# A change to a kernel

A Trainium2 kernel in raw Bass. Each change is traced through the code before it is run; then its result is given, and at the end why.

## The inputs

From the reference program:

~~~python
D_MODEL = 1024
BATCH = 1
SEQ = 128
DEPTH = 2
DEC_BATCH = 1
DEC_SEQ = 1024
PAST_LEN = 128
GRID_W = 64
EPS = 1e-6
CHUNK = 64
Q_BLOCK = 128
MLA_HEADS = 4
Q_LORA = 256
KV_LORA = 128
NOPE_DIM = 64
ROPE_DIM = 32
MLA_V_DIM = 64
ROPE_BASE = 10000.0
MLA_SCALE = (NOPE_DIM + ROPE_DIM) ** -0.5
GLA_HEADS = 4
GLA_DK = 64
GLA_DV = 64
GLA_GATE_RANK = 16
GLA_TAU = 16.0
GDN_HEADS = 8
GDN_DK = 64
GDN_DV = 64
CONV_W = 3
N_EXPERTS = 16
EXPERT_FF = 1024
EC_CAPACITY = 2
MLA_W = MLA_HEADS * MLA_V_DIM
GLA_QK = GLA_HEADS * GLA_DK
GLA_W = GLA_HEADS * GLA_DV
GDN_QK = GDN_HEADS * GDN_DK
GDN_W = GDN_HEADS * GDN_DV
MIX_W = MLA_W + GLA_W + GDN_W
IN_SIZES = (Q_LORA, KV_LORA, ROPE_DIM,
            GLA_QK, GLA_QK, GLA_W, 2 * GLA_GATE_RANK, GLA_W,
            GDN_QK, GDN_QK, GDN_W, GDN_W, 2 * GDN_HEADS, 2 * GDN_HEADS)
IN_DIM = sum(IN_SIZES)
kernel_name = 'hybrid_mla_gla_gdn_ec_flow_step'
~~~

The reference program's inputs, by name, type and shape:

~~~text
x_prompt: float32 [1, 128, 1024]
x_sample: float32 [1, 1024, 1024]
cache_ckv: float32 [1, 2, 128, 128]
cache_krope: float32 [1, 2, 128, 32]
state_gla: float32 [1, 2, 2, 4, 64, 64]
state_gdn: float32 [1, 2, 2, 8, 64, 64]
c: float32 [1, 1024]
c_ctx: float32 [1024]
w_in: float32 [2, 1024, 3552]
mla_q_norm: float32 [2, 256]
mla_wq_b: float32 [2, 256, 384]
mla_kv_norm: float32 [2, 128]
mla_wkv_b: float32 [2, 128, 512]
gla_wg: float32 [2, 2, 16, 256]
gla_bg: float32 [2, 2, 256]
gla_out_norm: float32 [2, 64]
gdn_conv: float32 [2, 3, 1536]
gdn_a_log: float32 [2, 2, 8]
gdn_dt_bias: float32 [2, 2, 8]
gdn_out_norm: float32 [2, 64]
w_out: float32 [2, 1024, 1024]
w_mod: float32 [2, 1024, 6144]
b_mod: float32 [2, 6144]
sandwich_norms: float32 [2, 4, 1024]
w_router: float32 [2, 1024, 16]
w_e1: float32 [2, 16, 1024, 1024]
w_e3: float32 [2, 16, 1024, 1024]
w_e2: float32 [2, 16, 1024, 1024]
~~~

## The kernel

This version passes the check below. Parts that the changes do not touch are left out, as marked.

~~~python
from contextlib import ExitStack, contextmanager
import numpy as np
import concourse.bass as bass
from concourse import mybir
F32 = mybir.dt.float32
I32 = mybir.dt.int32
U32 = mybir.dt.uint32
ALU = mybir.AluOpType
ACT = mybir.ActivationFunctionType
AX = mybir.AxisListType
P = 128
D = 1024
# ... lines 13 to 21 left out
H_MLA, NOPE, ROPE, VD = 4, 64, 32, 64
# ... lines 23 to 26 left out
H_GLA, GK = 4, 64
RANK = 16
TAU = 16.0
H_GDN = 8
# ... lines 31 to 36 left out
E_N = 16
# ... lines 38 to 58 left out
    def sb(self, name, shape, dt=F32):
        return self.ctx.enter_context(self.nc.sbuf_tensor(f"{self.name}_{name}", shape, dt))
    def ps(self, name, shape, dt=F32):
        return self.ctx.enter_context(self.nc.psum_tensor(f"{self.name}_{name}", shape, dt))
    def sem(self, name):
        s = self.ctx.enter_context(self.nc.semaphore(f"{self.name}_{name}"))
        self.sems.append(s)
        if not name.endswith("_steps"):
            self.nc.gpsimd.sem_inc(s, 1)
        return s
# ... lines 69 to 74 left out
        st = Stage(nc, name, ctx)
# ... lines 76 to 83 left out
        self.base, self.n = base, 0
# ... lines 85 to 109 left out
def modulation(nc, T, B, l):
    NB = 512
    with stage(nc, "mod") as st:
# ... lines 113 to 125 left out
        with st.block() as block:
            @block.sync
            def _(sp):
# ... lines 129 to 142 left out
                for c in range(2):
                    for i, j in enumerate((0, 1, 3, 4)):
                        sp.dma_start(colT[:, c, i, :], T["mod"][c, j * D:(j + 1) * D].rearrange("(k p) -> p k", p=P)).then_inc(table_in, 16)
                    for i, j in enumerate((2, 5)):
                        sp.dma_start(B.gate[:, i, c, :], T["mod"][c, j * D:(j + 1) * D].partition_broadcast(P)).then_inc(table_in, 16)
# ... lines 148 to 165 left out
            def _(dve):
                own, step = step_sem, Steps()
                dve.wait_ge(exp_done, 2)
                dve.tensor_scalar(e[:], e[:], 1.0, None, ALU.add).then_inc(own, step())
# ... lines 170 to 173 left out
                for n in range(12):
                    dve.wait_ge(prod_done, n + 2)
                    c = slice(n * NB, (n + 1) * NB)
                    dve.tensor_tensor(row[:, c], acc[0:2, n % 2, :], bias[:, c], ALU.add).then_inc(row_done[n % 2], 1)
                dve.wait_ge(table_in, 16 * 16 + 1)
                for c in range(2):
                    for i in range(2):
                        dve.scalar_tensor_tensor(B.scale[:, c, i, :], colT[:, c, 2 * i + 1, :], 1.0, gainT[:, i, :], ALU.add, ALU.mult).then_inc(own, step())
                        dve.tensor_copy(B.shift[:, c, i, :], colT[:, c, 2 * i, :]).then_inc(own, step())
                        dve.tensor_tensor(B.gate[:, i, c, :], B.gate[:, i, c, :], gain[:, i, :], ALU.mult).then_inc(own, step())
                dve.wait_ge(own, step.n)
def input_norm(nc, T, B, l, xmT):
    with stage(nc, "norm") as st:
# ... lines 187 to 192 left out
        with st.block() as block:
# ... lines 194 to 209 left out
            def _(dve):
                own, step = dve_steps, Steps()
                def body(t, c):
# ... lines 213 to 215 left out
                    for k in range(KD):
                        dve.tensor_scalar(xmT[:, k, bass.ds(t * P, P)], tr[:, k, :], B.scale[:, c, 0, k:k + 1],
                                               B.shift[:, c, 0, k:k + 1], ALU.mult, ALU.add).then_inc(own, step())
# ... lines 219 to 225 left out
            def _(pe):
                with pe.Fori(0, TILES) as t:
                    pe.wait_ge(xhat_done, t + 2)
                    for k in range(KD):
                        mm = pe.transpose(tr[:, k, :], xhat[:, k * P:(k + 1) * P], B.ident)
# ... lines 231 to 290 left out
def rotate(own, step, dve, out, x, cos, sin, tmp):
# ... lines 292 to 297 left out
    dve.tensor_tensor(out[..., 0::2], tmp[0], tmp[1], ALU.subtract).then_inc(own, step())
    dve.tensor_tensor(out[..., 1::2], tmp[2], tmp[3], ALU.add).then_inc(own, step())
# ... lines 300 to 304 left out
def latent_keys(nc, T, B, l, keysT, values):
    with stage(nc, "keys") as st:
# ... lines 307 to 325 left out
        with st.block() as block:
# ... lines 327 to 363 left out
            def _(pe):
                pe.wait_ge(w_in, 33)
                def body(s, kind):
                    op = Turns(s * 3)
                    pe.wait_ge(to_pe, op.next())
                    pe.transpose(tr[:, 0:P], ckv[:], B.ident).then_inc(from_pe, 1)
# ... lines 370 to 372 left out
                    for h in range(H_MLA):
                        mm = pe.transpose(trk[:, h, :], ka[:, h, :], B.ident)
# ... lines 375 to 377 left out
            def _(dve):
# ... lines 379 to 385 left out
                def body(s, kind):
                    pr = Turns(s * 3)
                    dve.wait_ge(rs_done, s + 2)
                    if kind == "prompt":
                        pass
# ... lines 391 to 420 left out
def attend(nc, T, B, l, keysT, values, prompt):
# ... lines 422 to 424 left out
    with stage(nc, "attp" if prompt else "atts") as st:
# ... lines 426 to 440 left out
        score, turned = st.ps("score", [P, 1536]), st.ps("turned", [P, 1536])
# ... lines 442 to 459 left out
        with st.block() as block:
# ... lines 461 to 503 left out
            def _(pe):
                pe.wait_ge(w_in, 33)
                def turn_latent(i):
                    pe.wait_ge(q_in, i * 16 + 17)
                    pe.wait_ge(q_ready, i * 3 + 1)
                    for k in range(2):
                        mm = pe.transpose(misc[:, k * P:(k + 1) * P], qin[:, k * P:(k + 1) * P], B.ident)
# ... lines 511 to 516 left out
                def turn_queries(i):
                    pe.wait_ge(q_ready, i * 3 + 3)
                    for h in range(H_MLA):
                        mm = pe.transpose(misc[:, h * P:(h + 1) * P], qa[:, h, :], B.ident)
# ... lines 521 to 524 left out
                def body(i, s):
# ... lines 526 to 533 left out
                    for h in range(H_MLA):
# ... lines 535 to 540 left out
                        for k in range(NK):
                            mm = pe.transpose(turned[:, k * P:(k + 1) * P], prob[:, h % 2, k * P:(k + 1) * P], B.ident)
# ... lines 543 to 550 left out
            def _(dve):
# ... lines 552 to 579 left out
                def body(i, s):
# ... lines 581 to 592 left out
                    for h in range(H_MLA):
# ... lines 594 to 598 left out
                        dve.tensor_copy(probT[:, h % 2, :], turned[:, 0:W]).then_inc(probT_done, 1)
# ... lines 600 to 609 left out
def scan_inputs(nc, T, B, l):
    CW = 3 * DQ
    GB, GL = 2 * H_GDN, 2 * GQ
    with stage(nc, "gate") as st:
# ... lines 614 to 639 left out
        with st.block() as block:
            @block.sync
            def _(sp):
# ... lines 643 to 657 left out
                for t in range(TILES):
                    s, R = t % 2, slice(t * P, (t + 1) * P)
# ... lines 660 to 670 left out
            def _(pe):
                pe.wait_ge(w_in, 81)
                def body(t, s, i):
                    pe.wait_ge(t_in, t * 80 + 81)
                    for d in range(2):
                        mm = pe.transpose(ptr[0:RANK, d, :], lr[:, s, d, :], B.ident)
# ... lines 677 to 683 left out
            def _(pool):
                own, step = psem, Steps()
                pool.wait_ge(w_in, 81)
                def body(t, s, i):
# ... lines 688 to 692 left out
                    pool.tensor_tensor(tmp[:, s], taps[:, s, 0, :], taps[:, s, 2, :], ALU.add).then_inc(mixed, 1)
# ... lines 694 to 726 left out
            def _(dve):
                own, step = dsem, Steps()
                dve.wait_ge(w_in, 81)
                def gate_logits(t, s):
                    dve.wait_ge(t_in, t * 80 + 81)
                    x = ba[:, s, GB:]
                    dve.tensor_tensor(x, x, dt[:], ALU.add).then_inc(own, step())
# ... lines 734 to 739 left out
                    dve.tensor_tensor(logit[:], pl[:], bg[:], ALU.add).then_inc(own, step())
# ... lines 741 to 743 left out
                    dve.tensor_tensor(y[:, s], y[:, s], tmp[:, s], ALU.add).then_inc(conv_done, 1)
                def gate_values(t, s):
                    dve.wait_ge(ln_done, t + 2)
                    x = ba[:, s, GB:]
                    dve.scalar_tensor_tensor(eb[:, 1, :], x, 0.0, eb[:, 1, :], ALU.max, ALU.add).then_inc(own, step())
                    dve.tensor_scalar(eb[:, 0, :], eb[:, 0, :], 1.0, None, ALU.add).then_inc(own, step())
                    dve.wait_ge(own, step.n)
                    dve.scalar_tensor_tensor(gates[:, s, GB:], eb[:, 1, :], -1.0, alog[:], ALU.mult, ALU.mult).then_inc(own, step())
                    dve.reciprocal(gates[:, s, 0:GB], eb[:, 0, :]).then_inc(own, step())
                    dve.wait_ge(lnl_done, t + 2)
                    dve.scalar_tensor_tensor(la[:, s], logit[:], 0.0, absl[:], ALU.min, ALU.subtract).then_inc(own, step())
                    dve.wait_ge(own, step.n)
                    dve.tensor_scalar(la[:, s], la[:, s], 1.0 / TAU, None, ALU.mult).then_inc(gates_ready, 1)
                def head_norms(t, s):
                    dve.wait_ge(sq_done, t + 2)
                    dve.tensor_reduce(ss[:], sq[:].rearrange("p (h e) -> p h e", e=GK), AX.X, ALU.add).then_inc(ss_done, 1)
                    dve.wait_ge(rs_done, t + 2)
                    dve.tensor_scalar(ss[:, 0:H_GDN], ss[:, 0:H_GDN], float(GK) ** -0.5, None, ALU.mult).then_inc(own, step())
                    dve.wait_ge(own, step.n)
                    qk = y[:, s, 0:2 * DQ].rearrange("p (h e) -> p h e", e=GK)
                    dve.tensor_tensor(qk, qk, ss[:].unsqueeze(2).to_broadcast([P, 2 * H_GDN, GK]), ALU.mult).then_inc(own, step())
                    dve.wait_ge(own, step.n)
                    dve.sem_inc(ready, 1)
                def body(t, s, i):
                    dve.wait_ge(stored[s], i * 48 + 1)
                    gate_logits(t, s)
                    gate_values(t, s)
                    head_norms(t, s)
                    dve.sem_clear(own)
# ... lines 773 to 778 stand in the diff
    N = 1 if prompt else TILES - 1
    H, G = H_GDN, H_GLA
    with stage(nc, "scanp" if prompt else "scans") as st:
        both = lambda name, shape: [st.sb(f"{name}{d}", shape) for d in range(2)]
# ... lines 783 to 805 stand in the diff
        mid_col = [B.midcols[:, 0:2], B.midcols[:, 2:4]]
        kd, qdl, vd = [qkv[d][:, 1] for d in range(2)], [qkv[d][:, 0] for d in range(2)], [qkv[d][:, 2] for d in range(2)]
        def heads(ap, n, w):
            return ap.unsqueeze(2).to_broadcast([ap.shape[0], n, w])
        def over(ap, n):
# ... lines 811 to 816 stand in the diff
                    for slot in slots:
                        for d in range(2):
                            part(d, 0, slot)
                settle()
                return
            def side(d, t, tail, head):
                for slot in range(SLOTS):
                    levels(d, t, slot)
                    other = tail if slot < TAIL else head
                    if other is not None:
                        others(1 - d, other, slot)
            for slot in range(TAIL, SLOTS):
                others(0, 0, slot)
            side(0, 0, None, 0)
            side(1, 0, 0, 1)
            settle()
            with eng.Fori(1, N - 1) as t:
                side(0, t, t - 1, t)
                side(1, t, t, t + 1)
                settle()
            side(0, N - 1, N - 2, N - 1)
            side(1, N - 1, N - 1, None)
            for slot in range(TAIL):
                others(1, N - 1, slot)
            settle()
        with st.block() as block:
            @block.sync
            def _(sp):
                if not prompt:
                    for d in range(2):
                        sp.dma_start(s_d[d][:], T["state_gdn"][0, l, d].rearrange("h k v -> k h v")).then_inc(s_in[d], 16)
                        sp.dma_start(s_g[d][:], T["state_gla"][0, l, d].rearrange("h k v -> k h v")).then_inc(s_in[d], 16)
# ... lines 849 to 861 left out
                def load_gdn(d, at):
                    R = bass.ds(at[0], P)
                    for dst, src in ((qkv[d][:].rearrange("p a h e -> p (a h e)"), T["qkv"][R, :]),
                                     (gate[d][:, 0:H], T["gates"][R, d * H:(d + 1) * H]),
                                     (gate[d][:, H:], T["gates"][R, 2 * H + d * H:2 * H + (d + 1) * H])):
# ... lines 867 to 872 left out
                if prompt:
                    for d in range(2):
                        sp.wait_ge(fdve[d], DVE_N + 1)
                        store(d, (0, 1))
                        sp.dma_start(T["new_gdn"][0, l, d].rearrange("h k v -> k h v"), s_d[d][:]).then_inc(stored[d], 16)
                        sp.dma_start(T["new_gla"][0, l, d].rearrange("h k v -> k h v"), s_g[d][:]).then_inc(stored[d], 16)
                        sp.wait_ge(stored[d], 49)
                else:
                    for d in range(2):
                        sp.wait_ge(fdve[d], 5)
                        load_gla(d, rows(d, 1))
                    def body(t, last):
                        now = [rows(d, t) for d in range(2)]
                        after = [None if last else rows(d, t + 1) for d in range(2)]
                        second = [None if last or isinstance(t, int) and t + 2 >= N else rows(d, t + 2) for d in range(2)]
                        for d in range(2):
                            sp.wait_ge(fdve[d], t * DVE_N + DVE_N + 1)
                            store(d, now[d])
                            if after[d]:
                                load_gdn(d, after[d])
                            if second[d]:
                                sp.wait_ge(fdve[d], t * DVE_N + DVE_N + 5)
                                load_gla(d, second[d])
                    with sp.Fori(0, N - 2) as t:
                        body(t, False)
                    body(N - 2, False)
                    body(N - 1, True)
                    for d in range(2):
                        sp.wait_ge(stored[d], 16 * N + 1)
            @block.tensor
            def _(pe):
                def levels(d, t, slot):
                    v = slot // 2
                    for g in range(2):
                        if slot % 2 == 0:
                            if v == 0:
                                pe.wait_ge(fdve[d], t * DVE_N + 7)
                            else:
# ... lines 911 to 924 stand in the diff
                        pe.wait_ge(gla_in[d], t * 32 + 33)
                        pe.wait_ge(fdve[d], t * DVE_N + 1)
                        pe.matmul(pY[d][:, 0:2, :], anchored[d], gla_la[d][:], start=True, stop=True)
                        for h in range(G):
                            mm = pe.matmul(pX[d][0:GK, 0, 2 * h:2 * h + 2], gla_la[d][:, h * GK:(h + 1) * GK], mid_col[d], start=True, stop=True)
                        mm.then_inc(fpe[d], 1)
                    if slot == 5:
                        pe.wait_ge(fdve[d], t * DVE_N + 3)
                        pe.sem_inc(passed, 1)
                        for h in range(G):
                            pe.transpose(pX[d][0:GK, h, :], qd[d][:, h, :], B.ident)
                            mm = pe.transpose(pX[d][0:GK, G + h, :], ki[d][:, h, :], B.ident)
                        mm.then_inc(fpe[d], 1)
                    if slot == 6:
                        pe.wait_ge(fact[d], t * ACT_N + 4)
                        for h in range(G):
                            mm = pe.matmul(pY[d][:, h, :], gT[d][:, G + h, :], gT[d][:, h, :], start=True, stop=True)
                        mm.then_inc(fpe[d], 1)
                    if slot == 7:
                        pe.wait_ge(fdve[d], t * DVE_N + 4)
                        for h in range(G):
                            pe.matmul(bank(pX[d], 0)[:, h, :], gA[d][:, h, :], gla[d][:, 2, h, :], start=True, stop=False)
                            pe.matmul(bank(pX[d], 0)[:, h, :], gT[d][:, h, :], s_m[d][:, h, :], start=False, stop=True)
                        for h in range(G):
                            mm = pe.matmul(bank(pX[d], 1)[0:GK, h, :], ki[d][:, h, :], gla[d][:, 2, h, :], start=True, stop=True)
                        mm.then_inc(fpe[d], 1)
                    if slot == 8:
                        pe.wait_ge(gdn_in[d], t * 48 + 49)
                        pe.wait_ge(fdve[d], t * DVE_N + 5)
                        la = gate[d][:, H:]
                        pe.matmul(pY[d][:, 0, 0:H], cum[d], la, start=True, stop=True)
                        pe.matmul(pY[d][:, 0, H:2 * H], B.ones[:], la, start=True, stop=True)
                        for h in range(H):
                            mm = pe.matmul(pX[d][:, h, :], la[:, h:h + 1].to_broadcast([P, P]), cum[d], start=True, stop=True)
                        mm.then_inc(fpe[d], 1)
                    if slot == 9:
                        pe.wait_ge(fdve[d], t * DVE_N + 6)
                        pe.sem_inc(passed, 1)
                        for h in range(H):
                            mm = pe.transpose(pY[d][0:GK, h, :], kd[d][:, h, :], B.ident)
                        mm.then_inc(fpe[d], 1)
                        for h in range(H):
                            mm = pe.transpose(pX[d][0:GK, h, :], qdl[d][:, h, :], B.ident)
                        mm.then_inc(fpe[d], 1)
                    if slot == 10:
                        pe.wait_ge(fact[d], t * ACT_N + 8)
                        for h in range(H):
                            pe.matmul(pX[d][:, h, :], kT[d][:, h, :], kT[d][:, h, :], start=True, stop=True)
                            mm = pe.matmul(pY[d][:, h, :], kT[d][:, h, :], qT[d][:, h, :], start=True, stop=True)
                        mm.then_inc(fpe[d], 1)
# ... lines 975 to 980 stand in the diff
                        mm.then_inc(fpe[d], 1)
                    if slot == 1:
                        pe.wait_ge(fact[d], t * ACT_N + 9)
                        for h in range(H):
                            pe.matmul(bank(pY[d], 0)[:, h, :], TT[d][:, h, :], Rv[d][:, h, :], start=True, stop=False)
                            mm = pe.matmul(bank(pY[d], 0)[:, h, :], nwT[d][:, h, :], s_d[d][:, h, :], start=False, stop=True)
                        mm.then_inc(fpe[d], 1)
                    if slot == 2:
                        pe.wait_ge(fdve[d], t * DVE_N + 8)
                        for h in range(H):
                            pe.matmul(bank(pX[d], 0)[:, h, :], qT[d][:, h, :], s_d[d][:, h, :], start=True, stop=True)
                            pe.matmul(bank(pX[d], 1)[:, h, :], A[d][:, h, :], VN[d][:, h, :], start=True, stop=True)
                            mm = pe.matmul(bank(pY[d], 1)[0:GK, h, :], kend[d][:, h, :], VN[d][:, h, :], start=True, stop=True)
                        mm.then_inc(fpe[d], 1)
                chunks(pe, levels, others, lambda: None)
            @block.scalar
# ... lines 997 to 1003 stand in the diff
                        y = pY[d][:, 0:2, :].rearrange("p a c -> p (a c)")
                        act.activation(E[d][:].rearrange("p h e -> p (h e)"), y, ACT.Exp).then_inc(own, step())
                        act.activation(Ei[d][:].rearrange("p h e -> p (h e)"), y, ACT.Exp, scale=-1.0).then_inc(fact[d], 1)
                        act.wait_ge(fdve[d], t * DVE_N + 2)
                        act.activation(emid[d][:], mid[d][:], ACT.Exp).then_inc(fact[d], 1)
                    if slot == 5:
                        act.wait_ge(fpe[d], t * PE_N + 3)
                        act.activation(gT[d], pX[d][0:GK], ACT.Copy).then_inc(fact[d], 1)
                    if slot == 9:
                        act.wait_ge(fdve[d], t * DVE_N + 6)
                        act.activation(eg[d][:], gg[d][:], ACT.Exp).then_inc(fact[d], 1)
                        act.activation(decay[d][:], decay[d][:], ACT.Exp).then_inc(fact[d], 1)
                        act.wait_ge(fpe[d], t * PE_N + 7)
                        act.activation(kT[d][:], pY[d][0:GK], ACT.Copy).then_inc(fact[d], 1)
                        act.wait_ge(fpe[d], t * PE_N + 8)
                        act.activation(qT[d][:], pX[d][0:GK], ACT.Copy).then_inc(fact[d], 1)
                    if slot == 0:
                        act.wait_ge(fpe[d], t * PE_N + 10)
                        act.activation(nwT[d][:], pX[d][0:GK], ACT.Copy, scale=-1.0).then_inc(fact[d], 1)
                def settle():
                    act.wait_ge(own, step.n)
                    act.sem_clear(own)
                    step.restart()
                chunks(act, levels, others, settle)
            @block.gpsimd
            def _(pool):
                def levels(d, t, slot):
                    if slot % 2 and slot < 10:
                        v = slot // 2 + 2
                        for g in range(2):
                            pool.wait_ge(z_made[d][g], t * LEVELS + v)
                        pool.tensor_tensor(ST[v % 2][d][:], S[d][:], over(B.masks[:, 5 + 7 * d + v, :], H), ALU.mult).then_inc(fpool[d], 1)
                    if slot == 11:
                        pool.tensor_tensor(kend[d][:], kd[d], heads(eg[d][:, 2, :], H, GK), ALU.mult)
                        pool.tensor_tensor(Rv[d][:], vd[d], heads(gate[d][:, 0:H], H, GK), ALU.mult)
                        pool.tensor_tensor(Rk[d][:], kd[d], heads(gg[d][:, 1, :], H, GK), ALU.mult).then_inc(fpool[d], 1)
                def others(d, t, slot):
                    if slot == 9:
                        pool.wait_ge(fact[d], t * ACT_N + 6)
                        pool.tensor_tensor(decay[d][:], decay[d][:], over(cum[d], H), ALU.mult).then_inc(fpool[d], 1)
                    if slot == 12:
                        pool.wait_ge(fdve[d], t * DVE_N + 7)
                        for v in range(2):
                            pool.tensor_tensor(ST[v][d][:], S[d][:], over(B.masks[:, 5 + 7 * d + v, :], H), ALU.mult).then_inc(fpool[d], 1)
                chunks(pool, levels, others, lambda: None)
            @block.vector
            def _(dve):
# ... lines 1051 to 1056 stand in the diff
                    else:
                        dve.wait_ge(s_in[d], 33)
                dve.wait_ge(own, step.n)
                dve.sem_clear(own)
                step.restart()
                def levels(d, t, slot):
                    v = slot // 2
                    for g in range(2):
# ... lines 1065 to 1080 stand in the diff
                        mg = pX[d][0:GK, 0, 0:2 * G].rearrange("p (h a) -> p h a", a=2)
                        dve.tensor_copy(mid[d][:, :, 0:2], mg).then_inc(own, step())
                        dve.wait_ge(own, step.n)
                        dve.tensor_tensor(mid[d][:, :, 2], mid[d][:, :, 1], mid[d][:, :, 0], ALU.subtract).then_inc(fdve[d], 1)
                    if slot == 4:
                        dve.wait_ge(fact[d], t * ACT_N + 2)
                        dve.scalar_tensor_tensor(qd[d][:], gla[d][:, 0], float(GK) ** -0.5, E[d][:], ALU.mult, ALU.mult).then_inc(own, step())
                        dve.tensor_tensor(ki[d][:], gla[d][:, 1], Ei[d][:], ALU.mult).then_inc(fdve[d], 1)
# ... lines 1089 to 1104 stand in the diff
                        dve.wait_ge(own, step.n)
                        dve.tensor_tensor(gg[d][:, 2, :], gg[d][:, 1, :], gg[d][:, 0, :], ALU.subtract).then_inc(own, step())
                        for h in range(H):
                            dve.tensor_scalar(decay[d][:, h, :], pX[d][:, h, :], gg[d][:, 0, h:h + 1], 0.0, ALU.subtract, ALU.min).then_inc(own, step())
                        dve.wait_ge(own, step.n)
                        dve.sem_inc(fdve[d], 1)
                    if slot == 10:
                        dve.wait_ge(fact[d], t * ACT_N + 5)
                        dve.tensor_tensor(gg[d][:, 1, :], eg[d][:, 0, :], gate[d][:, 0:H], ALU.mult).then_inc(own, step())
                        dve.wait_ge(own, step.n)
                    if slot == 10:
                        dve.wait_ge(fpe[d], t * PE_N + 9)
                        dve.wait_ge(fpool[d], t * POOL_N + 2)
                        dve.tensor_tensor(S[d][:], pX[d][:], decay[d][:], ALU.mult).then_inc(own, step())
                        dve.tensor_tensor(A[d][:], pY[d][:], decay[d][:], ALU.mult).then_inc(own, step())
                        dve.wait_ge(own, step.n)
                        dve.sem_inc(fdve[d], 1)
                    if slot == 1:
                        dve.wait_ge(fpe[d], t * PE_N + 11)
# ... lines 1124 to 1129 stand in the diff
                        dve.wait_ge(own, step.n)
                        dve.tensor_tensor(o, o, bank(pX[d], 1), ALU.add).then_inc(own, step())
                        dve.tensor_tensor(s_d[d][:], s_d[d][:], bank(pY[d], 1)[0:GK], ALU.add).then_inc(own, step())
                        dve.wait_ge(own, step.n)
                        dve.sem_inc(fdve[d], 1)
                def settle():
                    dve.wait_ge(own, step.n)
                    dve.sem_clear(own)
                    step.restart()
                chunks(dve, levels, others, settle)
def mixer_output(nc, T, B, l):
    W3 = 768
    NH = W3 // GK
    with stage(nc, "mixer") as st:
        wout = st.sb("wout", [P, KD, D])
        wr = st.sb("wr", [P, KD, E_N])
        gain = st.sb("gain", [P, 2, GK])
        o = st.sb("o", [P, D])
        ob, z = st.sb("ob", [P, W3]), st.sb("z", [P, W3])
        ss = st.sb("ss", [P, NH])
        rs = st.sb("rs", [P, 2])
        oT = st.sb("oT", [P, KD, P])
        sq = st.sb("sq", [P, D])
        branch = st.sb("branch", [P, D])
        xhat = st.sb("xhat", [P, 2, D])
        xT = st.sb("xT", [P, KD, P])
        mx, den = st.sb("mx", [P, 1]), st.sb("den", [P, 1])
# ... lines 1157 to 1178 left out
        with st.block() as block:
# ... lines 1180 to 1209 left out
            def _(act):
# ... lines 1211 to 1218 left out
                def turned(t):
                    act.wait_ge(o_turned, t + 2)
                    act.wait_ge(y_prod, t + 1)
                    act.activation(oT[:], tr[:], ACT.Copy).then_inc(oT_done, 1)
                for t in range(2):
                    rows(t)
                    turned(t)
# ... lines 1226 to 1228 left out
                def body(t, s):
# ... lines 1230 to 1245 left out
                    if ahead(t, 2):
                        turned(t + 2)
# ... lines 1248 to 1251 left out
            def _(pe):
                pe.wait_ge(w_in, 65)
                def turn(t):
                    pe.wait_ge(o_done, t + 2)
                    pe.wait_ge(oT_done, t + 1)
                    for k in range(KD):
                        mm = pe.transpose(tr[:, k, :], o[:, k * P:(k + 1) * P], B.ident)
# ... lines 1259 to 1269 left out
                def body(t, s):
# ... lines 1271 to 1273 left out
                    for k in range(KD):
                        mm = pe.transpose(xtr[:, k, :], xhat[:, s, k * P:(k + 1) * P], B.ident)
# ... lines 1276 to 1283 left out
                    pe.transpose(at[0:E_N + 2, 0:P], af[:], B.ident).then_inc(aff_turned, 1)
                turns(pe, body)
            @block.vector
            def _(dve):
# ... lines 1288 to 1290 left out
                def rows(t):
# ... lines 1292 to 1294 left out
                    dve.tensor_tensor(m, m, ob[:], ALU.add).then_inc(own, step())
# ... lines 1296 to 1298 left out
                    dve.tensor_reduce(ss[:], ob[:].rearrange("p (h e) -> p h e", e=GK), AX.X, ALU.add).then_inc(ss_done, 1)
# ... lines 1300 to 1312 left out
                def body(t, s):
                    c = 0 if isinstance(t, int) and t == 0 else 1
                    dve.wait_ge(yrs_done, t + 2)
                    dve.scalar_tensor_tensor(branch[:], acc[:], rs[:, 0:1], B.gate[:, 0, c, :], ALU.mult, ALU.mult).then_inc(branch_done, 1)
                    dve.wait_ge(branch_done, t + 2)
                    dve.tensor_tensor(B.x[:, t, :], B.x[:, t, :], branch[:], ALU.add).then_inc(x_done, 1)
# ... lines 1319 to 1324 left out
                    for k in range(KD):
                        dve.tensor_scalar(xT[:, k, :], xtr[:, k, :], B.scale[:, c, 1, k:k + 1], B.shift[:, c, 1, k:k + 1], ALU.mult, ALU.add).then_inc(own, step())
# ... lines 1327 to 1346 left out
def experts(nc, T, B, l):
# ... lines 1348 to 1350 left out
    with stage(nc, "ffn") as st:
# ... lines 1352 to 1366 left out
        token, gate = st.sb("token", [P, 2, E_N + 2]), st.sb("gate", [P, 2, E_N + 2])
# ... lines 1368 to 1372 left out
        idx_done, turned, xT_done, h_prod, silu_done, h_done, yT_done = (
            st.sem(x) for x in ("idx_done", "turned", "xT_done", "h_prod", "silu_done", "h_done", "yT_done"))
# ... lines 1375 to 1386 left out
        with st.block() as block:
            @block.sync
            def _(sp):
# ... lines 1390 to 1392 left out
                def body(e, s, first):
                    for j in range(KF):
                        r = j % RING
                        c = slice(j * P, (j + 1) * P)
# ... lines 1397 to 1406 left out
            def _(pool):
# ... lines 1408 to 1412 left out
                def scatter(e):
                    pool.wait_ge(y_done, e + 2)
                    pool.sem_inc(passed, 1)
                    for src, n, k in ((ye, P, 0), (yp, CAP_P, 1)):
                        at = bass.IndirectOffsetOnAxis(ap=s_idx[0:n, k:k + 1].bitcast(U32), axis=0)
                        pool.indirect_dma_start(T["moe"], at, src[:], None, compute_op=ALU.add).then_inc(scattered, 16)
# ... lines 1419 to 1423 left out
                def body(e, s, first):
                    pool.wait_ge(turned, e + 2)
# ... lines 1426 to 1434 left out
            def _(pe):
                def turn_x(e):
                    pe.wait_ge(gathered, l * ((E_N + 1) * 32) + (e * 32 + 32))
                    for k in range(KD):
                        pe.transpose(tr[:, k * P:(k + 1) * P], xe[:, k * P:(k + 1) * P], B.ident)
                    for k in range(KD):
                        mm = pe.transpose(trp[:, k * CAP_P:(k + 1) * CAP_P], xp[:, k * P:(k + 1) * P], B.ident[0:CAP_P, 0:CAP_P])
                    mm.then_inc(turned, 1)
                def turn_y(e, half):
                    if half == 0:
                        pe.wait_ge(yT_done, e * 2 + 3)
                        for k in range(KD):
                            pe.transpose(tr[:, k * P:(k + 1) * P], yT[:, k, 0:CAP_S], B.ident)
                    else:
                        pe.wait_ge(half_done, e + 2)
                    for k in range(4):
                        mm = pe.transpose(trp[0:CAP_P, k * P:(k + 1) * P], yT[:, 4 * half + k, CAP_S:], B.ident)
# ... lines 1452 to 1500 left out
            def _(act):
# ... lines 1502 to 1504 left out
                def body(e, s, first):
# ... lines 1506 to 1511 left out
                    for b in (1, 2):
                        n = min(PER_BANK, KD - b * PER_BANK)
                        ins = act.activation(yT[:, b * PER_BANK:b * PER_BANK + n, :].rearrange("p k n -> p (k n)"), acc[:, b, 0:n * CAP], ACT.Copy)
# ... lines 1515 to 1517 left out
            def _(dve):
                own, step = dsem, Steps()
                dve.memset(counts[:], 0.0).then_inc(own, step())
                dve.tensor_tensor(later[:], B.masks[:, 2, :], B.ident, ALU.subtract).then_inc(own, step())
                dve.tensor_copy(pair[:, :, 0], B.ids[:, 0:TILES]).then_inc(own, step())
                def rank_tile(t):
# ... lines 1524 to 1527 left out
                    if a > lo:
                        dve.tensor_scalar(junk[:, 0:a - lo], row[:, lo:a], mine, 0.0, ALU.is_ge, ALU.add, accum_out=counts[:, t, 0:1]).then_inc(own, step())
                    dve.tensor_scalar(junk[:, a - lo:hi - lo], row[:, a:hi], mine, 0.0, ALU.is_gt, ALU.add, accum_out=counts[:, t, 1:2]).then_inc(own, step())
# ... lines 1531 to 1535 left out
                def rank_end():
                    dve.wait_ge(own, step.n)
                    dve.tensor_reduce(rank[:], counts[:], AX.X, ALU.add).then_inc(own, step())
# ... lines 1539 to 1542 left out
                def rank_picked(e):
                    dve.wait_ge(picked, e + 2)
                    for src, n, k in ((slot_s, P, 0), (slot_p, CAP_P, 1)):
                        dve.tensor_copy(token[0:n, k, bass.ds(e, 1)], src[:, 0:1]).then_inc(own, step())
                        dve.tensor_copy(gate[0:n, k, bass.ds(e, 1)], src[:, 1:2]).then_inc(own, step())
# ... lines 1548 to 1555 left out
                def modulate(e, s):
                    dve.wait_ge(turned, e + 2)
                    for k in range(KD):
                        dve.tensor_scalar(xT[:, s, k, 0:CAP_S], tr[:, k * P:(k + 1) * P], B.scale[:, 1, 1, k:k + 1], B.shift[:, 1, 1, k:k + 1], ALU.mult, ALU.add).then_inc(own, step())
# ... lines 1560 to 1563 left out
                    dve.tensor_tensor(xT[:, s, :, CAP_S:], xT[:, s, :, CAP_S:], sh, ALU.add).then_inc(xT_done, 1)
                def output(e, half):
                    dve.wait_ge(y_turned, e * 2 + half + 2)
                    if half == 0:
                        dve.tensor_scalar(ye[:], tr[:], gate[:, 0, bass.ds(e, 1)], None, ALU.mult).then_inc(own, step())
                    dve.tensor_scalar(yp[:, half * 512:(half + 1) * 512], trp[0:CAP_P, :], gate[0:CAP_P, 1, bass.ds(e, 1)], None, ALU.mult).then_inc(own, step())
                    dve.wait_ge(own, step.n)
                    dve.sem_inc(half_done if half == 0 else y_done, 1)
# ... lines 1572 to 1616 left out
def expert_residual(nc, T, B, l):
    with stage(nc, "resid") as st:
# ... lines 1619 to 1623 left out
        with st.block() as block:
# ... lines 1625 to 1641 left out
            def _(dve):
                own, step = dsem, Steps()
                for t in range(TILES):
                    dve.wait_ge(rs_done, t + 2)
                    yt = y[:, t % 2]
                    dve.scalar_tensor_tensor(yt, yt, rs[:, t % 2:t % 2 + 1], B.gate[:, 1, 1 if t else 0, :], ALU.mult, ALU.mult).then_inc(own, step())
                    dve.wait_ge(own, step.n)
                    dve.tensor_tensor(B.x[:, t, :], B.x[:, t, :], yt, ALU.add).then_inc(added, 1)
# ... lines 1650 to 1658 left out
class Buffers:
    pass
def host_constants():
# ... lines 1662 to 1673 left out
    half = ROPE // 2
    freqs = (ROPE_BASE ** (-np.arange(0, half, 2, dtype=np.float32) / half)).astype(np.float32)
# ... lines 1676 to 1679 left out
    rope = np.concatenate([np.stack([np.ones((P, half)), np.zeros((P, half))], 1).astype(np.float32), rope])
    rope = np.ascontiguousarray(rope.reshape(TILES, P, 2, half).transpose(1, 0, 2, 3))
# ... lines 1682 to 1692 left out
def build(nc, T, last_stage=99):
    with ExitStack() as ctx:
        B = Buffers()
        sb = lambda n, s: ctx.enter_context(nc.sbuf_tensor(n, s, F32))
        B.gathered = ctx.enter_context(nc.semaphore("gathered"))
        B.scattered = ctx.enter_context(nc.semaphore("scattered"))
        B.x = sb("x_res", [P, TILES, D])
        B.masks = sb("masks_sb", [P, 19, P])
        B.ident = B.masks[:, 0, :]
        B.rope = sb("rope_sb", [P, TILES, 2, ROPE // 2])
        B.ids = sb("ids_sb", [P, TILES + P + 4])
        B.midcols = B.ids[:, TILES + P:]
        B.zero = sb("zero", [P, 32])
        B.ones = sb("ones", [P, P])
        B.eps = sb("eps", [P, 1])
        B.scale = sb("scale", [P, 2, 2, KD])
        B.shift = sb("shift", [P, 2, 2, KD])
        B.gate = sb("gate", [P, 2, 2, D])
        B.aff = sb("aff", [P, TILES, E_N + 2])
        ctx.enter_context(nc.allow_non_contiguous_dma(reason="small tables are turned on the way in"))
# ... lines 1713 to 1749 left out
~~~

## The check

Each version is built for the chip and then run in the instruction-level simulator with its race detector on. The run must end, and the outputs must be finite and agree with the reference within bounds. A version can fail by a data race, a semaphore race, a deadlock, NaN or inf, wrong values, a read of memory that it has not written, or a refusal by the build. The simulator fills memory that was never written with NaN and refuses most reads of bytes that still belong to an earlier tile.

## Change 1, to the kernel above

~~~diff
--- before.py
+++ after.py
@@ -773,6 +773,7 @@
                     step.restart()
                 turns(dve, body)
 LEVELS = 7
+HALF = P // 2
 PE_N, DVE_N, ACT_N, POOL_N = 11, 8, 8, 2 + LEVELS
 TAIL, SLOTS = 3, 2 * LEVELS
 def scan(nc, T, B, l, prompt):
@@ -783,23 +784,27 @@
         qkv, gla, gla_la, gate = both("qkv", [P, 3, H, GK]), both("gla", [P, 3, G, GK]), both("gla_la", [P, GQ]), both("gate", [P, 16])
         decay = both("decay", [P, H, P])
         S, ST = both("S", [P, H, P]), [both("Sa", [P, H, P]), both("Sb", [P, H, P])]
-        A, Ti, TT, Y = both("A", [P, H, P]), both("Ti", [P, H, P]), both("TT", [P, H, P]), both("Y", [P, H, P])
+        A, TT, Y = both("A", [P, H, P]), both("TT", [P, H, P]), both("Y", [P, H, P])
+        Tn, TTn, Yn = both("Tn", [P, H, HALF]), both("TTn", [P, H, HALF]), both("Yn", [P, H, HALF])
+        ident_n = st.sb("ident_n", [P, HALF])
         kT, qT = both("kT", [GK, H, P]), both("qT", [GK, H, P])
         nwT = kT
         Rk, Rv, kend, VN = both("Rk", [P, H, GK]), both("Rv", [P, H, GK]), both("kend", [P, H, GK]), both("VN", [P, H, GK])
-        s_d, s_g, s_m = both("s_d", [GK, H, GK]), both("s_g", [GK, G, GK]), both("s_m", [GK, G, GK])
+        s_d, s_g = both("s_d", [GK, H, GK]), both("s_g", [GK, G, GK])
         gg, eg = both("gg", [P, 3, H]), both("eg", [P, 3, H])
         mid, emid = both("mid", [GK, G, 3]), both("emid", [GK, G, 3])
         E, Ei = both("E", [P, G, GK]), both("Ei", [P, G, GK])
-        gkv = both("gkv", [GK, G, GK])
         out = both("out", [P, 768])
-        gT = [TT[d][0:GK] for d in range(2)]
+        gT = [S[d][0:GK] for d in range(2)]
+        Y_last = decay
+        gkv, s_m = [Rk[d][0:GK, 0:G] for d in range(2)], [Rk[d][0:GK, G:2 * G] for d in range(2)]
         gA = both("gA", [P, G, P])
         qd, ki = E, Ei
         pX, pY = [st.ps(f"pX{d}", [P, H, P]) for d in range(2)], [st.ps(f"pY{d}", [P, H, P]) for d in range(2)]
         fpe, fdve, fact, fpool = ([st.sem(f"{x}_done{d}") for d in range(2)] for x in ("pe", "dve", "act", "pool"))
         gla_in, gdn_in, stored, s_in = ([st.sem(f"{x}{d}") for d in range(2)] for x in ("gla_in", "gdn_in", "stored", "state_in"))
-        z_made, y_made, u_made, t_made = ([[st.sem(f"{x}{d}{g}") for g in range(2)] for d in range(2)] for x in ("z", "y", "u", "t"))
+        z_made, y_made, y_whole, u_made, t_made, t_whole = ([[st.sem(f"{x}{d}{g}") for g in range(2)] for d in range(2)]
+                                                            for x in ("z", "y", "yw", "u", "t", "tw"))
         asem, dsem, passed = st.sem("act_steps"), st.sem("dve_steps"), st.sem("passed")
         cum = [B.masks[:, 1, :], B.masks[:, 2, :]]
         anchored = [B.masks[:, 3, :], B.masks[:, 4, :]]
@@ -811,6 +816,7 @@
             return ap.unsqueeze(1).to_broadcast([ap.shape[0], n, ap.shape[1]])
         bank = lambda p, b: p[:].rearrange("p (b h) c -> p b (h c)", b=2)[:, b, :].rearrange("p (h e) -> p h e", e=GK)
         half = [slice(0, H // 2), slice(H // 2, H)]
+        blocks = [slice(0, HALF), slice(HALF, P)]
         def chunks(eng, levels, others, settle):
             if prompt:
                 for part, slots in ((others, range(TAIL, SLOTS)), (levels, range(SLOTS)), (others, range(TAIL))):
@@ -911,14 +917,18 @@
                                 pe.wait_ge(t_made[d][g], t * LEVELS + v + 1)
                             pe.wait_ge(fpool[d], t * POOL_N + (2 + v) + 1)
                             for h in range(H)[half[g]]:
-                                mm = pe.matmul(pX[d][:, h, :], ST[v % 2][d][:, h, :], Ti[d][:, h, :] if v else B.ident, start=True, stop=True)
+                                mm = pe.matmul(pX[d][:, h, 0:HALF], ST[v % 2][d][:, h, :], Tn[d][:, h, :] if v else ident_n[:], start=True, stop=True)
                             mm.then_inc(z_made[d][g], 1)
                         else:
-                            pe.wait_ge(y_made[d][g], t * LEVELS + v + 2)
+                            if 0 < v < LEVELS - 1:
+                                pe.wait_ge(t_whole[d][g], t * (LEVELS - 1) + v + 1)
+                                pe.wait_ge(y_made[d][g], t * LEVELS + v + 2)
+                                for h in range(H)[half[g]]:
+                                    pe.matmul(pY[d][:, h, 0:HALF], TT[d][:, h, :], Yn[d][:, h, :], start=True, stop=True)
+                            pe.wait_ge(y_whole[d][g], t * LEVELS + v + 2)
+                            turned = Y_last if v == LEVELS - 1 else Y
                             for h in range(H)[half[g]]:
-                                if 0 < v < LEVELS - 1:
-                                    pe.matmul(pY[d][:, h, :], TT[d][:, h, :], Y[d][:, h, :], start=True, stop=True)
-                                mm = pe.matmul(pX[d][:, h, :], Y[d][:, h, :], TT[d][:, h, :] if v else B.ident, start=True, stop=True)
+                                mm = pe.matmul(pX[d][:, h, 0:HALF], turned[d][:, h, :], TTn[d][:, h, :] if v else ident_n[:], start=True, stop=True)
                             mm.then_inc(u_made[d][g], 1)
                 def others(d, t, slot):
                     if slot == 3:
@@ -975,6 +985,7 @@
                     if slot == 0:
                         for g in range(2):
                             pe.wait_ge(t_made[d][g], t * LEVELS + LEVELS + 1)
+                            pe.wait_ge(t_whole[d][g], t * (LEVELS - 1) + LEVELS)
                         pe.wait_ge(fpool[d], t * POOL_N + 10)
                         for h in range(H):
                             mm = pe.matmul(pX[d][0:GK, h, :], Rk[d][:, h, :], TT[d][:, h, :], start=True, stop=True)
@@ -997,7 +1008,20 @@
             def _(act):
                 own, step = asem, Steps()
                 def levels(d, t, slot):
-                    pass
+                    v = slot // 2
+                    for g in range(2):
+                        hs = half[g]
+                        if slot % 2 == 0:
+                            act.wait_ge(y_made[d][g], t * LEVELS + v + 2)
+                            if v < LEVELS - 1:
+                                act.activation(Y[d][blocks[0], hs, blocks[0]], Yn[d][blocks[0], hs, :], ACT.Copy)
+                                act.activation(Y[d][blocks[1], hs, blocks[1]], Yn[d][blocks[1], hs, :], ACT.Copy).then_inc(y_whole[d][g], 1)
+                            else:
+                                act.activation(Y_last[d][:, hs, blocks[d]], Yn[d][:, hs, :], ACT.Copy).then_inc(y_whole[d][g], 1)
+                        elif v < LEVELS - 1:
+                            act.wait_ge(t_made[d][g], t * LEVELS + v + 2)
+                            act.activation(TT[d][blocks[0], hs, blocks[0]], TTn[d][blocks[0], hs, :], ACT.Copy)
+                            act.activation(TT[d][blocks[1], hs, blocks[1]], TTn[d][blocks[1], hs, :], ACT.Copy).then_inc(t_whole[d][g], 1)
                 def others(d, t, slot):
                     if slot == 3:
                         act.wait_ge(fpe[d], t * PE_N + 2)
@@ -1051,6 +1075,9 @@
                 own, step = dsem, Steps()
                 for d in range(2):
                     dve.memset(gA[d][:], 0.0).then_inc(own, step())
+                    dve.memset(Y[d][:], 0.0).then_inc(own, step())
+                    dve.memset(TT[d][:], 0.0).then_inc(own, step())
+                    dve.tensor_copy(ident_n[blocks[d], :], B.ident[blocks[d], blocks[d]]).then_inc(own, step())
                     if prompt:
                         dve.memset(s_d[d][:], 0.0).then_inc(own, step())
                         dve.memset(s_g[d][:], 0.0).then_inc(own, step())
@@ -1065,16 +1092,17 @@
                         hs = half[g]
                         if slot % 2 == 0:
                             dve.wait_ge(z_made[d][g], t * LEVELS + v + 2)
-                            dve.tensor_tensor(Y[d][:, hs], pX[d][:, hs], heads(gate[d][:, hs], H // 2, P), ALU.mult).then_inc(y_made[d][g], 1)
+                            dve.tensor_tensor(Yn[d][:, hs], pX[d][:, hs, 0:HALF], heads(gate[d][:, hs], H // 2, HALF), ALU.mult).then_inc(y_made[d][g], 1)
                         else:
                             dve.wait_ge(u_made[d][g], t * LEVELS + v + 2)
                             if v == 0:
-                                dve.tensor_tensor(Ti[d][:, hs], over(B.ident, H // 2), Y[d][:, hs], ALU.subtract)
-                                dve.tensor_tensor(TT[d][:, hs], over(B.ident, H // 2), pX[d][:, hs], ALU.subtract).then_inc(t_made[d][g], 1)
+                                dve.tensor_tensor(Tn[d][:, hs], over(ident_n[:], H // 2), Yn[d][:, hs], ALU.subtract)
+                                dve.tensor_tensor(TTn[d][:, hs], over(ident_n[:], H // 2), pX[d][:, hs, 0:HALF], ALU.subtract).then_inc(t_made[d][g], 1)
+                            elif v < LEVELS - 1:
+                                dve.tensor_tensor(Tn[d][:, hs], Tn[d][:, hs], pY[d][:, hs, 0:HALF], ALU.subtract)
+                                dve.tensor_tensor(TTn[d][:, hs], TTn[d][:, hs], pX[d][:, hs, 0:HALF], ALU.subtract).then_inc(t_made[d][g], 1)
                             else:
-                                if v < LEVELS - 1:
-                                    dve.tensor_tensor(Ti[d][:, hs], Ti[d][:, hs], pY[d][:, hs], ALU.subtract)
-                                dve.tensor_tensor(TT[d][:, hs], TT[d][:, hs], pX[d][:, hs], ALU.subtract).then_inc(t_made[d][g], 1)
+                                dve.tensor_scalar(TT[d][blocks[d], hs, blocks[1 - d]], pX[d][blocks[d], hs, 0:HALF], -1.0, None, ALU.mult).then_inc(t_made[d][g], 1)
                 def others(d, t, slot):
                     if slot == 3:
                         dve.wait_ge(fpe[d], t * PE_N + 2)
@@ -1089,16 +1117,16 @@
                     if slot == 6:
                         dve.wait_ge(fact[d], t * ACT_N + 3)
                         dve.wait_ge(fpe[d], t * PE_N + 4)
-                        dve.tensor_tensor(s_m[d][:], s_g[d][:], heads(emid[d][:, :, 0], G, GK), ALU.mult).then_inc(own, step())
+                        dve.tensor_tensor(s_m[d], s_g[d][:], heads(emid[d][:, :, 0], G, GK), ALU.mult).then_inc(own, step())
                         dve.copy_predicated(gA[d][:], over(cum[d], G).bitcast(U32), pY[d][:, 0:G, :]).then_inc(fdve[d], 1)
                     if slot == 7:
                         dve.wait_ge(fpe[d], t * PE_N + 5)
                         dve.wait_ge(stored[d], t * 16 + 1)
                         dve.tensor_copy(out[d][:, 0:GQ].rearrange("p (h e) -> p h e", e=GK), bank(pX[d], 0)[:, 0:G, :]).then_inc(own, step())
-                        dve.tensor_tensor(gkv[d][:], bank(pX[d], 1)[0:GK, 0:G, :], heads(emid[d][:, :, 2], G, GK), ALU.mult).then_inc(own, step())
+                        dve.tensor_tensor(gkv[d], bank(pX[d], 1)[0:GK, 0:G, :], heads(emid[d][:, :, 2], G, GK), ALU.mult).then_inc(own, step())
                         dve.tensor_tensor(s_g[d][:], s_g[d][:], heads(emid[d][:, :, 1], G, GK), ALU.mult).then_inc(own, step())
                         dve.wait_ge(own, step.n)
-                        dve.tensor_tensor(s_g[d][:], s_g[d][:], gkv[d][:], ALU.add).then_inc(fdve[d], 1)
+                        dve.tensor_tensor(s_g[d][:], s_g[d][:], gkv[d], ALU.add).then_inc(fdve[d], 1)
                     if slot == 8:
                         dve.wait_ge(fpe[d], t * PE_N + 6)
                         dve.tensor_copy(gg[d][:, 0:2, :], pY[d][:, 0, 0:2 * H].rearrange("p (a h) -> p a h", h=H)).then_inc(own, step())
@@ -1124,6 +1152,7 @@
                         dve.tensor_copy(VN[d][:], bank(pY[d], 0)).then_inc(fdve[d], 1)
                     if slot == 2:
                         dve.wait_ge(fpe[d], t * PE_N + 12)
+                        dve.memset(TT[d][blocks[d], :, blocks[1 - d]], 0.0).then_inc(own, step())
                         o = out[d][:, GQ:].rearrange("p (h e) -> p h e", e=GK)
                         dve.tensor_tensor(o, bank(pX[d], 0), heads(eg[d][:, 0, :], H, GK), ALU.mult).then_inc(own, step())
                         dve.tensor_tensor(s_d[d][:], s_d[d][:], heads(eg[d][0:GK, 1, :], H, GK), ALU.mult).then_inc(own, step())
~~~

### Trace

1. Hunks in order.
 - `HALF = P // 2`, so 64.
 - Buffers: `Ti` goes; `Tn`, `TTn`, `Yn` of [128, 8, 64] and `ident_n` [128, 64] come. `gT` moves from `TT` to `S`, `Y_last` is `decay`, and `gkv`, `s_m` become quarters of `Rk`. Semaphores `y_whole`, `t_whole` are added per d and g.
 - `blocks` holds the two 64-wide halves.
 - PE levels: products 64 columns wide, new waits. PE slot 0 also waits on `t_whole`.
 - ACT levels: was `pass`, now copies `Yn` into `Y` or `Y_last`, and `TTn` into `TT`.
 - DVE setup: memsets of `Y`, `TT`; fill of `ident_n`.
 - DVE levels: narrow updates; v=6 writes one off-diagonal block of `TT`.
 - DVE others: `s_m[d]`, `gkv[d]` without `[:]`; slot 2 clears that block of `TT`.

2. Algebra, v=0 to 5. Level v joins blocks of 2^v, so through v=5 everything lies in the two 64x64 diagonal blocks. `ST.T @ Tn` gives row m the sum over k in m's own half, which is the stacked narrow product. With `ident_n[p, c]` taken from `B.ident[blocks[d], blocks[d]]`, v=0 gives the stacked transpose. `TT.T @ Yn` and `Y.T @ TTn` need `TT` and `Y` zero off the diagonal blocks: the setup memsets make them so, and ACT writes only `[blocks[i], hs, blocks[i]]`.

3. Algebra, v=6. `cum[d]` masks S; for d=0, consistent with a forward scan, S[k, m] needs k before m. `Yn` is then nonzero in rows 64..127 and means columns 0..63, which is `blocks[0]`, as `Y_last[d][:, hs, blocks[d]]` has it; d=1 mirrors it. Are the other 64 columns of `decay` a danger? They become output rows of `blocks[1 - d]`, while DVE reads only `pX[d][blocks[d], hs, 0:HALF]`. They are finite, being exp of a value clamped at 0, times a mask. `TT[blocks[d], hs, blocks[1 - d]]` was zero, so writing minus the product equals the old subtraction. The mask contents are in left-out lines; seven doublings to 128 fix v=6 as the 64-wide merge.

4. Counts. Each added semaphore starts at 1. `y_whole` gains 7 per chunk: wait `t * LEVELS + v + 2` at t=0, v=0 is 2, at v=6 is 8; at t=3, v=2 it is 25 = 1 + 21 + 3. `t_whole` gains 6: at t=0, v=1 the wait is 2, reached by v=0's copy; at v=5 it is 6; slot 0 waits 7. At the last t=7 (N = 8) slot 0 waits 49 = 1 + 48. Each has one incrementer, ACT, and none is cleared mid-stage.

5. Deadlock question: ACT now blocks inside levels, so can its work in others starve? At slot 2, PE makes z, DVE makes `y_made`, ACT makes `y_whole`; PE consumes that at slot 3. ACT's others at slot 9 waits on `fpe` 7 and 8 from PE others slot 9, after PE levels slot 9, which needs ACT levels slot 8, already issued. ACT others slot 3 needs `fdve` 2 from DVE others slot 3, behind `u_made` of slot 3, which needs ACT levels slot 2. ACT others slot 0 waits for PE slot 0, which needs all of the other d's `t_whole`, ended at ACT slot 11 of the previous side. Every edge points to an earlier slot or the same slot earlier. The prompt branch uses the same slot order on all engines, so no cycle forms.

6. Hazards on the narrow buffers.
 - `Yn`: ACT reads it at level v; DVE rewrites at v+1 after `z_made`, and PE waited `y_whole[d][g]` before that z.
 - `Y`: ACT rewrites at v+1 after `y_made`, behind PE's v products.
 - `TTn`: ACT reads after `t_made`; DVE rewrites at v+1 after `u_made`, and PE at v+1 in 1..5 waited `t_whole` first. At v=6 DVE leaves `TTn` alone, and the next chunk's v=0 lies behind PE slot 0's wait.
 - `TT`: ACT rewrites after `t_made`, which is after `u_made`, so PE's read is over.
 - The first copy of each ACT pair has no increment. The Trainium skill says the ScalarE queue is strict FIFO, and updates attached to an engine instruction fire on its completion; this rests on the pair retiring in order on that engine.
 - DVE's own `Tn` write is likewise before the `TTn` write that increments; its next read comes through PE and `z_made`.

7. `TT` off-diagonal block. DVE writes it at slot 13 while ACT's v=5 copy may be pending: the bytes are disjoint, `blocks[d] x blocks[1 - d]` against diagonal blocks. PE slot 0 waits both semaphores. The clear at slot 2 follows `fpe` 12, after PE's slot 0 and 1 reads, and the `dve.wait_ge(own, step.n)` below it closes before the next chunk's increments.

8. Aliases.
 - `gT` in `S`: Pool's last read of S is levels slot 9, met by PE through `fpool` at slot 12, before the `fpe` that ACT awaits at the next slot 5. DVE rewrites S at slot 10 after `fpe` 9, behind PE's slot 7 read of `gT`.
 - `Y_last`: `decay` is last read by DVE at slot 10, closed by `dve.wait_ge(own, step.n)`; ACT writes at slot 12 after `y_made`. DVE rewrites at the next slot 8, after `u_made`.
 - `s_m`, `gkv` in `Rk`: PE's read of `Rk` at slot 0 ends before DVE passes `fpe` 11; the next `s_m` write is slot 6. Pool rewrites `Rk` at levels slot 11; its slot 12 wait on `fdve` 7 already covers PE slot 7 and DVE's sum. The two occupy heads 0..3 and 4..7, so they do not overlap.

9. PSUM. `pX` and `pY` are two banks each; half g is one bank. PE overwrites z in bank g only after `y_whole`, hence after DVE's read; z at v+1 waits `t_made`. `start=True` groups are single matmuls there, so the cleared bits harm nothing.

10. Operands. ACT and DVE outputs at partitions 64..127 match their input partitions, fp32. Two-input DVE calls all start at partition 0. `Rk[d][0:GK, 0:G]` is already an access pattern, so `s_m[d]` and `s_m[d][:, h, :]` are usable. `ident_n` is written before the `own` wait, so before PE's first read via `fdve`.

11. Space. Removed per partition: 8192 (`Ti`) + 2048 + 2048 = 12288. Added: 3 x 2 x 2048 + 256 = 12544, net +256. Per d the stage is 72032 bytes, so 144320 with `ident_n`. The printed `B` buffers come to about 66240, giving 210560 against about 212992. About 2.4 KiB remains, unless left-out lines allocate more that is live here.

12. No fault survives. The riskiest new access is ACT's write of `decay` as `Y_last`, with half its columns stale when PE reads them; it is closed by the `blocks[d]` row restriction in DVE's `tensor_scalar` and by the `y_whole` wait. The forecast is a pass, with small residual doubt over space and unseen masks.

Verdict before the run: it passes the check (chance of passing: 88 in 100).

### Result

The version passed the check.

## Why change 1 passed

A near version was refused by the build:

~~~text
AssertionError: ran out of SBUF while allocating tensor scanp_gA1 (dt.float32[128, 4, 128]); need 2048B, have 96B (base=229248, top=229344)
  line 1755, in build: scan(nc, T, B, l, True)
  line 801, in scan: gA = both("gA", [P, G, P])
  line 783, in <lambda>: both = lambda name, shape: [st.sb(f"{name}{d}", shape) for d in range(2)]
  line 60, in sb: return self.ctx.enter_context(self.nc.sbuf_tensor(f"{self.name}_{name}", shape, dt))
~~~

From that version to this one:

~~~diff
--- before.py
+++ after.py
@@ -791,12 +791,12 @@
         nwT = kT
         Rk, Rv, kend, VN = both("Rk", [P, H, GK]), both("Rv", [P, H, GK]), both("kend", [P, H, GK]), both("VN", [P, H, GK])
-        s_d, s_g, s_m = both("s_d", [GK, H, GK]), both("s_g", [GK, G, GK]), both("s_m", [GK, G, GK])
+        s_d, s_g = both("s_d", [GK, H, GK]), both("s_g", [GK, G, GK])
         gg, eg = both("gg", [P, 3, H]), both("eg", [P, 3, H])
         mid, emid = both("mid", [GK, G, 3]), both("emid", [GK, G, 3])
         E, Ei = both("E", [P, G, GK]), both("Ei", [P, G, GK])
-        gkv = both("gkv", [GK, G, GK])
         out = both("out", [P, 768])
         gT = [S[d][0:GK] for d in range(2)]
         Y_last = decay
+        gkv, s_m = [Rk[d][0:GK, 0:G] for d in range(2)], [Rk[d][0:GK, G:2 * G] for d in range(2)]
         gA = both("gA", [P, G, P])
         qd, ki = E, Ei
@@ -1118,5 +1118,5 @@
                         dve.wait_ge(fact[d], t * ACT_N + 3)
                         dve.wait_ge(fpe[d], t * PE_N + 4)
-                        dve.tensor_tensor(s_m[d][:], s_g[d][:], heads(emid[d][:, :, 0], G, GK), ALU.mult).then_inc(own, step())
+                        dve.tensor_tensor(s_m[d], s_g[d][:], heads(emid[d][:, :, 0], G, GK), ALU.mult).then_inc(own, step())
                         dve.copy_predicated(gA[d][:], over(cum[d], G).bitcast(U32), pY[d][:, 0:G, :]).then_inc(fdve[d], 1)
                     if slot == 7:
@@ -1124,8 +1124,8 @@
                         dve.wait_ge(stored[d], t * 16 + 1)
                         dve.tensor_copy(out[d][:, 0:GQ].rearrange("p (h e) -> p h e", e=GK), bank(pX[d], 0)[:, 0:G, :]).then_inc(own, step())
-                        dve.tensor_tensor(gkv[d][:], bank(pX[d], 1)[0:GK, 0:G, :], heads(emid[d][:, :, 2], G, GK), ALU.mult).then_inc(own, step())
+                        dve.tensor_tensor(gkv[d], bank(pX[d], 1)[0:GK, 0:G, :], heads(emid[d][:, :, 2], G, GK), ALU.mult).then_inc(own, step())
                         dve.tensor_tensor(s_g[d][:], s_g[d][:], heads(emid[d][:, :, 1], G, GK), ALU.mult).then_inc(own, step())
                         dve.wait_ge(own, step.n)
-                        dve.tensor_tensor(s_g[d][:], s_g[d][:], gkv[d][:], ALU.add).then_inc(fdve[d], 1)
+                        dve.tensor_tensor(s_g[d][:], s_g[d][:], gkv[d], ALU.add).then_inc(fdve[d], 1)
                     if slot == 8:
                         dve.wait_ge(fpe[d], t * PE_N + 6)
~~~

The tightest place is SBUF space. The rule comes from the message: a tensor must fit between `base` and `top`. In the near version `gA1` needed 2048 B and had 96 B, so it was 1952 B short.

That version still allocated `s_m` and `gkv` as tensors of their own. Each is `[GK, G, GK]` in fp32, so 1024 B per partition and 2048 B over both directions, 4096 B together. The line `gkv, s_m = [Rk[d][0:GK, 0:G] for d in range(2)], [Rk[d][0:GK, G:2 * G] for d in range(2)]` puts them into `Rk` and allocates nothing. `base` before `gA1` falls to 225152, and 2144 B remain once it is placed.

The alias must also be safe in time. `s_m` takes heads 4 to 7 and `gkv` heads 0 to 3, so they are disjoint. DVE writes `s_m` at slot 6, after it has passed the `fpe[d]` wait of slot 1, which follows PE's slot 0 read of `Rk`. Pool refills `Rk` at levels slot 11, and by then its own `pool.wait_ge(fdve[d], t * DVE_N + 7)` lies behind PE's slot 7 read and DVE's add of `gkv[d]`.

The trace in hindsight. The forecast was right. Step 11 decides space and step 8 the aliases that pay for it. Step 11 is false in its total: "About 2.4 KiB remains" is 2144 B by the message, 229344 - (229248 - 4096 + 2048). Its 12288 B removed, 12544 B added and 72032 B per direction recount correctly. Its total rested on left-out allocations; the pass settles that doubt. Step 3 rested on unprinted masks; the matching outputs settle it for these inputs. Step 6 leaves the uncounted first copy of each ACT pair to in-order retirement, and a simulator pass does not settle that for the chip (not run). The counts in step 4 hold: 25 at t=3, v=2 and 49 at t=7. Step 7 is wrong, without harm, that "ACT's v=5 copy may be pending" when DVE writes the block: given the in-order retirement of step 6, ACT's slot 12 copy retires behind the v=5 copies, and it raises the `y_whole` that PE awaits before the `u_made` that DVE awaits at slot 13.

To carry over. When a change splits or adds buffers in a nearly full SBUF, add up the allocations in bytes. For each tensor then folded into another, check disjoint slices and the waits between the last read of one use and the first write of the next.
